# A change to a kernel

A Trainium2 kernel in raw Bass. Each change is traced through the code before it is run; then its result is given, and at the end why.

## The inputs

From the reference program:

~~~python
D_MODEL = 1024
BATCH = 1
SEQ = 512
DEPTH = 2
GRID_W = 64
CTX_LEN = 256
HEAD_DIM = 64
GROUP_W = D_MODEL // 4
N_HEADS = GROUP_W // HEAD_DIM
N_KV_HEADS = N_HEADS // 2
GQ = N_HEADS // N_KV_HEADS
KV_W = N_KV_HEADS * HEAD_DIM
IN_W = 5 * GROUP_W + 2 * (GROUP_W + 2 * KV_W)
SHORT_CONV = 3
CONF_CONV = 31
WINDOW = 128
Q_BLOCK = 128
N_EXPERTS = 16
EXPERT_FF = D_MODEL
CAPACITY_FACTOR = 2
ROPE_THETA = 10000.0
EPS = 1e-6
DEPTH_2 = 1
GDN_HEADS = 4
GDN_HEAD_DIM = 128
GDN_WIDTH = GDN_HEADS * GDN_HEAD_DIM
CONV_WIDTH = 4
CHUNK = 64
SWA_HEADS = 8
SWA_HEAD_DIM = 64
SWA_WIDTH = SWA_HEADS * SWA_HEAD_DIM
DILATED_CONFIGS = ((128, 1), (512, 4), (2048, 16))
BAND_BLOCK = 128
MIX_WIDTH = GDN_WIDTH + SWA_WIDTH
IN_SIZES = (3 * GDN_WIDTH, GDN_WIDTH, GDN_HEADS, GDN_HEADS, SWA_WIDTH, SWA_WIDTH, SWA_WIDTH)
IN_COLS = sum(IN_SIZES)
IN_SPLITS = tuple(int(c) for c in np.cumsum(IN_SIZES)[:-1])
D_FF = 2816
FFN_CONV_WIDTH = 3
RMS_EPS = 1e-6
L2_EPS = 1e-6
def setup_inputs(seed=0):
    out = dict(first_inputs(seed))
    for name, value in second_inputs(seed + 1).items():
        if name != "x":
            out[name + "_2"] = value
    return out
def setup_inputs(seed=0):
    import zlib
    import numpy as np
    out = dict(_drawn_inputs(seed))
    spreads = {}
    factors = {'ada_b': 2.932,
     'norm1_g': 6.313,
     'norm2_g': 6.537,
     'conv_b_b': 64.0,
     'conv_ln_g': 200.0,
     'conv_ln_b': 200.0,
     'sink': 8.0,
     'q_norm_g': 57.565,
     'k_norm_g': 179.969,
     'final_g': 4.461,
     'ln1_2': 3.564,
     'gdn_norm_2': 6.349,
     'ln2_2': 11.122,
     'ln_f_2': 21.485}
    for name, (base, spread) in spreads.items():
        noise = np.random.default_rng([zlib.crc32(name.encode()), seed]).standard_normal(out[name].shape)
        drawn = base * np.exp(spread * noise) if base else spread * noise
        out[name] = __import__('jax').numpy.asarray(drawn.astype(out[name].dtype))
    for name, factor in factors.items():
        out[name] = (out[name] * factor).astype(out[name].dtype)
    return out
~~~

## The kernel

This version passes the check below. Parts that the changes do not touch are left out, as marked.

~~~python
import numpy as np
import concourse.bass as bass
from concourse import mybir
from contextlib import ExitStack
F32 = mybir.dt.float32
F32R = mybir.dt.float32r
U32 = mybir.dt.uint32
ALU = mybir.AluOpType
ACT = mybir.ActivationFunctionType
AX = mybir.AxisListType
D = 1024
# ... lines 12 to 18 stand in the diff
V_C, V_CC = 0, 8
V_L = 16
V_ADA, V_N1, V_N2, V_CA, V_CB, V_CBB, V_LG, V_LB, V_LN = 0, 48, 56, 64, 70, 132, 134, 136, 138
V_LN1, V_LN2, V_CQ, V_FC = V_L + 2 * V_LN, V_L + 2 * V_LN + 8, V_L + 2 * V_LN + 16, V_L + 2 * V_LN + 64
NVEC = V_FC + 66
R_GDN, R_SINK, R_QK = 0, 128, 136
NROW = R_QK + 768
C_ID, C_ONE, C_MP, C_MN, C_IOTA, C_ROPE, C_LEV, C_CAU = 0, 128, 256, 384, 512, 576, 1088, 1984
C_TOK = 2112
BG_W = 36
NCONST = C_TOK + 6
# ... lines 30 to 50 left out
class Ring:
    def __init__(self, slots, freed):
        self.slots, self.freed, self.i = slots, freed, -1
    def take(self, *free):
        self.i += 1
        k, before = self.slots[self.i % len(self.slots)], {}
# ... lines 57 to 60 left out
        return k, [(done.sem, n) for done, n in before.items()]
def shaped(mem, off, dims):
    n = int(np.prod(dims))
    assert off + n <= mem.shape[1], (off, n)
    v = mem[:, off:off + n]
    if len(dims) == 1:
        return v
# ... lines 68 to 77 stand in the diff
        for k0, nj, c0, cw in halves:
            ld = dict(name=name, lead=lead, row=row + 128 * k0, col=col + c0, nj=nj, cw=cw, at=laid.get(name, 0),
# ... lines 80 to 93 stand in the diff
        for u in units:
            add("ada_w", (l,), 0, 8, u * 512, 512, "raw")
    ada(0, range(4))
    for l in range(2):
        first, start = len(loads), len(steps)
        for c0, cw in ((768, 512), (0, 512), (512, 256)):
            add("w_in", (l,), 0, 8, c0, cw, "f")
        for c0 in (1280, 1792):
# ... lines 102 to 107 left out
        for half in (0, 512):
            add("w_out", (l,), 0, 8, half, 512, "k")
        for e in range(17):
# ... lines 111 to 117 left out
            if e == 0:
                wide = len(loads) - (4 if l else 5)
# ... lines 120 to 122 left out
        for ld in loads[wide:]:
            ld["slots"] = (7, 8, 9, 4, 5, 6, 10, 0, 1, 2, 3) if l else (4, 5, 6, 8, 3, 12, 13, 9, 11, 1, 2, 0)
        for ld in loads[wide - (4 if l else 3):]:
            ld["expert"] = True
        if l == 0:
            last = len(loads)
# ... lines 129 to 131 left out
    for c0 in (0, 512, 1024):
        add("w_in2", (), 0, 8, c0, 512, "f")
    add("w_bg2", (), 0, 8, 0, BG_W, "f")
    for c0 in (2056, 2568):
        add("w_in2", (), 0, 8, c0, 512, "f")
    add("w_in2", (), 0, 8, 3080, 512, "k")
    add("w_in2", (), 0, 8, 1536, 512, "k")
    third, mix = len(loads), len(steps)
# ... lines 140 to 161 stand in the diff
        layer = ld["lead"][0] if "expert" in ld else layer
        if k >= NRING and (k, layer) not in fresh and not k in (4, 5, 6, 10):
            fresh.add((k, layer))
            ld["fresh"] = layer
        last[k] = ld
        for st in ld["steps"]:
# ... lines 168 to 177 stand in the diff
    ahead, done = [], 0
    for used in range(len(steps)):
        now = []
# ... lines 181 to 187 stand in the diff
                break
# ... lines 189 to 195 stand in the diff
    return (max(0, t - 1), min(4, t + 2)) if m == 0 else (0, 4)
def groups(m, t, h):
    b0, b1 = span(m, t)
    return (2 * (b1 - b0 + 2) + 3) // 4
def attention_plan(l, need_ctx):
    T = 6
    items = [(m, t, h) for m in range(2) for t in range(T if need_ctx else 4) for h in (0, 2, 1, 3)]
    parts = [0, 1] if need_ctx else [0]
    units = [(0, u) for u in range(4, 12)] + [(1, u) for u in EARLY] if need_ctx else []
    plan, keys, now = [], [], [0]
# ... lines 206 to 253 left out
    pairs = len(items) // 2
# ... lines 255 to 309 left out
    for _ in later:
# ... lines 311 to 313 left out
    parts = (0, 1) if need_ctx else (0,)
# ... lines 315 to 317 left out
def experts_plan(need_ctx):
    T = 6 if need_ctx else 4
    plan, late, work = [], [], []
    picked, routed, sent, done, given, spreads = set(), set(), [], {}, set(), set()
# ... lines 322 to 372 left out
        for half in range(2):
# ... lines 374 to 387 left out
        for _ in range((2, 0)[q] if need_ctx else (0, 2)[q]):
# ... lines 389 to 433 left out
    plan = []
# ... lines 435 to 488 left out
def program(nc, vecs, rows, frow, heads, consts, hconst, bias, x, ctxt, ada_w, w_in, w_out, router,
            w_gate, w_up, w_down, w_in2, w_bg2, w_out2, w_gate2, w_up2, w_down2, out):
    with ExitStack() as es:
# ... lines 492 to 495 left out
        VEC = sb("VEC", 128, NVEC)
        ROW = sb("ROW", 128, NROW)
        CON = sb("CON", 128, NCONST)
        RT_W = sb("ROUTER", 128, 2, 8, 32)
        X = sb("X", 128, 6, D)
        RING = sb("RING", 128, NRING, 2048)
        with nc.sbuf_tensor("WHL", [128, 2, NQ, 1024], F32R) as WHL:
            WH, WL = WHL[:, 0, :, :], WHL[:, 1, :, :]
        WIDE = sb("WIDE", 128, 3, 2048)
# ... lines 505 to 514 left out
        with nc.sbuf_tensor("AS", [128, 15360], F32R) as AS:
            pass
        AR = sb("AR", 128, 15360)
        with nc.sbuf_tensor("RR", [128, 12288], F32R) as RR:
            pass
        RF = sb("RF", 128, 12288)
        VECY, TM0, TM1 = sb("VECY", 128, 1024)[:, :], sb("TM0", 128, 512)[:, :], sb("TM1", 128, 512)[:, :]
# ... lines 522 to 531 left out
        weights_in = [sem(f"weights_in{i}") for i in range(NRING + 11)]
        P, A, V, G = Done(pe), Done(act), Done(dve), Done(pool)
        N_CONSTS = 16 * 3
        def ar(off, *dims):
            return shaped(AR, off, dims)
        def rf(off, *dims):
            return shaped(RF, off, dims)
        def asp(off, *dims):
# ... lines 540 to 546 stand in the diff
            n = ld["nj"] * ld["cw"]
            return weights_at[ld["name"]][ld["at"]:ld["at"] + 128 * n].rearrange("(p n) -> p n", n=n)
        def landing(ld):
            if ld["slot"] < NRING:
                b = RING[:, ld["slot"], :]
            elif ld["slot"] == NRING:
                b = X[:, 4:6, :].rearrange("p a b -> p (a b)")
            elif ld["slot"] < NRING + 4:
                b = WIDE[:, ld["slot"] - NRING - 1, :]
            else:
                b = (rf(8192, 2048), rf(10240, 2048), ar(4096, 2048), rf(6144, 2048), ar(2048, 2048),
                     *(X[:, t:t + 2, :].rearrange("p a b -> p (a b)") for t in (0, 2)))[ld["slot"] - NRING - 4]
            return b[:, 0:ld["nj"] * ld["cw"]]
        def load_buffer(ld):
# ... lines 561 to 568 stand in the diff
            return PS[:, 512 * k[0]:512 * k[-1] + 512]
        def score(l, i, wl):
# ... lines 571 to 582 left out
        AB, CH, UB, SG = ar(6144, 2, 768), ar(7680, 2, 768), ar(9216, 2, 768), ar(10752, 2, 768)
# ... lines 584 to 634 left out
        HTH2, HTL2 = rr(0, 8, 512), rr(4096, 8, 512)
# ... lines 636 to 645 left out
        WF, XS = WIDE[:, :, :].rearrange("p a b -> p (a b)"), X[:, 4:6, :].rearrange("p a b -> p (a b)")
# ... lines 647 to 656 left out
        RW, NWT = ar(8192, 4, 4, 128), ar(6144, 4, 512)
        ST, VNS, OS = AT[:, 0, :], [AT[:, 1, :], AT[:, 2, :]], [AT[:, 3, :], CMS[0]]
        YAT = rf(2048, 4, 512)
        YH2 = [asp(512 * j, 512) for j in range(4)] + [rr(8192 + 512 * j, 512) for j in range(4)]
# ... lines 661 to 675 stand in the diff
                            ).then_inc(tokens_in[t // 2], 16)
            e.dma_start(X[:, 4:6, :], ctxt.rearrange("(t p) d -> p t d", p=128)).then_inc(tokens_in[2], 16)
            for ld in loads:
                if "consts" in ld:
                    e.dma_start(CON[:, C_MP:NCONST], consts[:, C_MP:NCONST]).then_inc(consts_in, 16)
                    e.dma_start(ROW[:, :], rows.to_broadcast([128, NROW])).then_inc(consts_in, 16)
# ... lines 682 to 699 left out
                if ld["after"] is not None:
                    e.wait_ge(pe, P["w", ld["after"]])
                if ld["before"] is not None:
                    for st in ld["before"]["steps"]:
                        if st["raw"]:
                            e.wait_ge(pe, P["w", st["i"]])
                        elif st["pool"]:
# ... lines 707 to 712 stand in the diff
                        e.wait_ge(sums_out, 16 * 6)
                    elif layer == 0 and ld["slot"] in (9, 11):
# ... lines 715 to 718 left out
                    elif ld["slot"] != NRING:
                        e.wait_ge(pe, P["pv", 1, 31])
                e.dma_start(landing(ld), in_dram(ld)).then_inc(weights_in[ld["slot"]], 16)
            for t in range(4):
                e.wait_ge(dve, V["out", t])
                e.dma_start(out[128 * t:128 * t + 128, :], HN3[:, t, :]).then_inc(stored, 16)
            e.wait_ge(stored, 64)
        def tensor(e):
            todo, freed = iter(steps), {}
            every = Ring([(i,) for i in range(8)], freed)
            def bank(ring, key, *free):
                k, before = ring.take(*free)
                for s, n in before:
                    e.wait_ge(s, n)
                where[key] = k
                return held(*key)
            def weights():
                st = next(todo)
                if st["raw"]:
                    ld = loads[st["load"]]
                    e.wait_ge(weights_in[ld["slot"]], 16 * ld["n"])
                    return st, load_buffer(ld), None
                if st["pool"]:
                    e.wait_ge(pool, G["lo", st["i"]])
                else:
                    e.wait_ge(dve, V["lo", st["i"]])
                return (st, *halves(st))
# ... lines 746 to 750 left out
            def ada(ring, l, u, q):
# ... lines 752 to 759 left out
                st, w, _ = weights()
# ... lines 761 to 763 left out
            def turn_tiles(hn, key, name, free, features=range(8), tiles=range(4)):
                if tiles[0] == 0:
                    for j in features:
                        bank(every, name(j), free(j))
                for t in tiles:
                    e.wait_ge(dve, V["hn", key, t])
                    for j in features:
                        ins = e.transpose(held(*name(j))[:, 128 * t:128 * t + 128], hn[:, t, 128 * j:128 * j + 128], IDN)
                        if t == 3:
                            ins.then_inc(pe, P(name(j)))
# ... lines 774 to 780 left out
            def project(l, need_ctx):
                parts = [(0, 0, 512)] + ([(1, 512, 256)] if need_ctx else [])
# ... lines 783 to 949 left out
            def route(l, need_ctx):
                T = 6 if need_ctx else 4
# ... lines 952 to 992 left out
                def tokens(a, xs, st, w, begin, end):
                    for i in range(4):
                        j, r = st["k0"] + i, 64 * (i % 2)
                        ins = e.matmul(a[r:r + 64, :], xs[:, j, 0:64], w[:, i, :], start=begin and i < 2, stop=end and i > 1)
                    return ins
# ... lines 998 to 1097 left out
            def columns(names, fresh=None, ring=every):
                for c, name in enumerate(names):
                    st, h, lo = weights()
                    o = bank(ring, name[1], (name[0], name[1]))
                    for j in range(8):
                        if c == 0 and fresh is not None:
                            e.wait_ge(dve, V[fresh, j])
                        e.matmul(o, h[:, j, :], HTH2[:, j, :], start=j == 0, stop=False)
                        e.matmul(o, h[:, j, :], HTL2[:, j, :], start=False, stop=False)
                        ins = e.matmul(o, lo[:, j, :], HTH2[:, j, :], start=False, stop=j == 7)
                    ins.then_inc(pe, P(("w", st["i"]), name[1]))
            def tokens(ring, name, on, k, n, hi, lo_, nt=4, steps=1, only=None, held_steps=None):
                held_steps = held_steps or [weights() for _ in range(steps)]
                for t in range(nt) if only is None else (only,):
                    if n == 0:
                        bank(ring, (*name, t), (on, (*name, t)))
                    o, z = held(*name, t), slice(128 * t, 128 * t + 128)
                    for m, (st, h, lo) in enumerate(held_steps):
                        for i in range(2):
                            j = n + 2 * m + i
                            e.matmul(o, hi(j)[:, z], h[:, i, :], start=j == 0, stop=False)
                            e.matmul(o, hi(j)[:, z], lo[:, i, :], start=False, stop=False)
                            ins = e.matmul(o, lo_(j)[:, z], h[:, i, :], start=False, stop=j == k - 1)
                        names = [(*name, t)] if n + 2 * m == k - 2 else []
                        if t == nt - 1:
                            ins.then_inc(pe, P(("w", st["i"]), *names))
                        elif names:
                            ins.then_inc(pe, P(*names))
# ... lines 1126 to 1314 left out
            st, h, lo = weights()
            o = bank(every, ("bg",), (A, ("beta",)), (V, ("graw",)))
            for j in range(8):
                for n, (w, x_) in enumerate(((h, HTH2), (h, HTL2), (lo, HTH2))):
# ... lines 1319 to 1322 left out
            for half in range(2):
                for n in range(4 * (1 - half), 8 - 4 * half, 2):
# ... lines 1325 to 1344 stand in the diff
                for st in next(todo):
                    if st["raw"]:
# ... lines 1347 to 1361 stand in the diff
                elif q == 2:
# ... lines 1363 to 1365 left out
                    e.activation(ROW4, held("ada", l, u), ACT.Copy).then_inc(act, A(("adarow", l, u)))
            def preload(fn, c):
                e.activation(SM[0:1, c:c + 1], CON[0:1, C_ONE:C_ONE + 1], fn)
            def square(dst, key, t, src, c):
                e.activation(dst, src[:, t, :], ACT.Square, accum_out=SM[:, c + t:c + t + 1]).then_inc(act, A(("ss", key, t)))
            def root(key, t, c):
                e.wait_ge(dve, V["ms", key, t])
                e.activation(SM[:, c + t:c + t + 1], SM[:, c + t:c + t + 1], ACT.Sqrt).then_inc(act, A(("rms", key, t)))
            def normalise(dst, key, ready, first=0):
                for t, (sm, n) in enumerate(ready, first):
                    e.wait_ge(sm, n)
                    square(dst[:, t, :], key, t, X, 0)
                    if t > first:
                        root(key, t - 1, 6)
                root(key, first + len(ready) - 1, 6)
# ... lines 1381 to 1395 left out
            def project(l, need_ctx):
                parts = [(0, 0, 512)] + ([(1, 512, 256)] if need_ctx else [])
# ... lines 1398 to 1548 left out
            def route(l, need_ctx):
                T = 6 if need_ctx else 4
# ... lines 1551 to 1648 left out
            def tokens(k):
                for n in range(0, k, 2):
                    weights()
            def columns(names, fin):
                for name in names:
                    weights()
                    fin(name)
# ... lines 1656 to 1802 left out
            for l in range(2):
                need_ctx = l == 0
                T = 6 if need_ctx else 4
# ... lines 1806 to 1854 left out
            e.activation(AZ, AZ, ACT.Exp, scale=-1.0).then_inc(act, A(("gexp",)))
# ... lines 1856 to 1859 left out
            tokens(8)
            tokens(6)
            preload(ACT.Sqrt, 504)
            normalise(HN3, "2c", [(dve, V["mix2", 1, t]) for t in range(4)])
# ... lines 1864 to 1900 stand in the diff
                    weights()
# ... lines 1902 to 1918 left out
            def mean_square(key, t, c=0):
                e.wait_ge(act, A["ss", key, t])
                e.tensor_scalar(SM[:, 6 + t:7 + t], SM[:, t:t + 1], 1.0 / D, EPS, ALU.mult, ALU.add).then_inc(dve, V(("ms", key, t)))
            def scaled(dst, key, t, gain=None):
                rs = SM[:, 6 + t:7 + t]
                e.wait_ge(act, A["rms", key, t])
# ... lines 1925 to 1939 left out
            def normalise(dst, key, n):
                for t in range(n):
                    mean_square(key, t)
                    if t:
                        scaled(dst, key, t - 1)
                scaled(dst, key, n - 1)
# ... lines 1946 to 1951 left out
            def project(l, need_ctx):
                parts = [(0, 0, 512)] + ([(1, 512, 256)] if need_ctx else [])
# ... lines 1954 to 1956 left out
                def convolve_some():
                    for s, tap in pieces[:each]:
                        t0, n = ((0, 512), (512, 256))[s]
# ... lines 1960 to 1967 left out
                        else:
                            j, i = tap
                            d, w = j - 15, vb + V_CB + 2 * j + i
                            lo, hi = max(0, -d), min(n, n - d)
# ... lines 1972 to 2208 left out
            def route(l, need_ctx):
                T = 6 if need_ctx else 4
# ... lines 2211 to 2220 left out
                    e.tensor_copy(PARTS[:, 512:768], held("parts", l, 1)[:, 0:256]).then_inc(dve, V(("parts", l, 1)))
# ... lines 2222 to 2254 left out
                e.tensor_tensor(PO[both, :], PO[both, :], MK[both, :], ALU.mult).then_inc(dve, V(("places", l)))
# ... lines 2256 to 2379 left out
            def tokens(name, k, residual=False, key=None, gain=None, later=0):
                for n in range(0, k - 2 * later, 2):
                    weights()
                if residual:
                    for t in range(4):
                        z = slice(512 * name[-1], 512 * name[-1] + 512)
                        e.wait_ge(pe, P[(*name, t)])
                        e.tensor_tensor(X[:, t, z], held(*name, t), X[:, t, z], ALU.add).then_inc(dve, V((*name, t)))
                        if key and name[-1]:
                            if gain is not None and t == 2:
                                e.wait_ge(rows_in, 32)
                            behind(HN3, key, t, 3, gain)
                for _ in range(later):
                    weights()
# ... lines 2394 to 2484 left out
                        e.tensor_tensor(AT[:, h, :], held("kk", h), WS[h], ALU.mult).then_inc(dve, V(("kkd", h)))
# ... lines 2486 to 2564 left out
            for l in range(2):
                need_ctx = l == 0
                T = 6 if need_ctx else 4
# ... lines 2568 to 2633 left out
            e.tensor_tensor_scan(GR, RESET, GR, 0.0, ALU.mult, ALU.add).then_inc(dve, V(("g",)))
            between()
# ... lines 2636 to 2673 stand in the diff
                rt, src = RTD[t], QKV[:, t, 512 + 64 * h0:512 + 384]
                sv = src.rearrange("p (h d) -> p h d", d=64)
# ... lines 2676 to 2679 left out
                e.tensor_tensor(sv, sv, SSD[:, t, h0:6].unsqueeze(2).to_broadcast([128, 6 - h0, 64]), ALU.mult
                                ).then_inc(pool, G())
                e.wait_ge(pool, G.n)
                e.tensor_tensor(src, src, ROW[:, R_QK + 384 * l + 64 * h0:R_QK + 384 * l + 384], ALU.mult
                                ).then_inc(pool, G())
                e.wait_ge(pool, G.n)
                if t < 4:
                    co = C_ROPE + 128 * t
                    cos = CON[:, co:co + 64].unsqueeze(1).to_broadcast([128, 6, 64])
                    e.tensor_tensor(T1.rearrange("p (h d) -> p h d", d=64), sv, cos, ALU.mult).then_inc(pool, G())
# ... lines 2690 to 2692 left out
                    for b_ in range(2):
                        for a_ in range(2):
                            sn = n5[:, a_, b_, :].unsqueeze(1).to_broadcast([128, 6, 16])
                            e.tensor_tensor(o5[:, :, a_, b_, :], s5[:, :, a_, 1 - b_, :], sn, ALU.mult).then_inc(pool, G())
                e.wait_ge(pool, G.n)
# ... lines 2698 to 2711 left out
            for l in range(2):
                need_ctx = l == 0
                nt = 6 if need_ctx else 4
# ... lines 2715 to 2765 left out
            for what, *k in plan2:
                if what in ("col", "tok", "early"):
                    weights()
                elif what == "values":
# ... lines 2770 to 2772 left out
                    e.tensor_tensor(VTOK[:, t, :, :], VTOK[:, t, :, :], by_token(BC, t), ALU.mult).then_inc(pool, G())
                elif what == "keys":
                    t, = k
                    e.wait_ge(act, A["tok", t, 4])
                    e.tensor_tensor(RW[:, t, :, :], KTOK[:, t, :, :], by_token(BC, t), ALU.mult).then_inc(pool, G())
                    e.wait_ge(pool, G.n)
                    e.wait_ge(act, A["eg",])
                    e.tensor_tensor(RW[:, t, :, :], RW[:, t, :, :], by_token(EG, t), ALU.mult).then_inc(pool, G(("rw", t)))
                elif what == "kdec":
                    t, = k
                    e.wait_ge(act, A["kdc",])
                    e.tensor_tensor(KTOK[:, t, :, :], KTOK[:, t, :, :], by_token(KDC, t), ALU.mult).then_inc(pool, G(("kdec", t)))
                elif what == "causal":
# ... lines 2786 to 2788 left out
                    e.tensor_tensor(d3, d3, cau, ALU.mult).then_inc(pool, G(("causal", h)))
                elif what == "mask":
                    n, h = k
                    mk = CON[:, C_LEV + 128 * n:C_LEV + 128 * n + 128].unsqueeze(1).to_broadcast([128, 4, 128])
                    if n == 1:
                        e.wait_ge(dve, V["qdec", h])
                    else:
                        e.wait_ge(pe, P["cm", n - 1, h])
# ... lines 2797 to 2803 stand in the diff
            done.again()
        block = es.enter_context(nc.Block())
        @block.sync
        def _(e):
            sync(e)
        @block.tensor
        def _(e):
            tensor(e)
        @block.scalar
        def _(e):
            scalar(e)
        @block.vector
        def _(e):
            vector(e)
        @block.gpsimd
        def _(e):
# ... lines 2820 to 2861 left out
def as_loaded(weights):
    loads, size = weight_steps()[0], {}
    for ld in loads:
        size[ld["name"]] = ld["at"] + 128 * ld["nj"] * ld["cw"]
    out = {name: np.empty(size[name], np.float32) for name in weights}
    for ld in loads:
        nj, cw, name = ld["nj"], ld["cw"], ld["name"]
# ... lines 2869 to 2917 left out
~~~

## The check

Each version is built for the chip and then run in the instruction-level simulator with its race detector on. The run must end, and the outputs must be finite and agree with the reference within bounds. A version can fail by a data race, a semaphore race, a deadlock, NaN or inf, wrong values, a read of memory that it has not written, or a refusal by the build. The simulator fills memory that was never written with NaN and refuses most reads of bytes that still belong to an earlier tile.

## Change 1, to the kernel above

~~~diff
--- before.py
+++ after.py
@@ -12,7 +12,8 @@
 NRING = 3
 NQ = 3
 LOOK = 2
-FFN = ((0, 1536), (1536, 2816))
+FFN = ((0, 8), (8, 16), (16, 22))
+SEVEN = (1, 2, 6, 5, 7, 3, 4)
 COLUMNS = (6, 7, 8, 9, 0, 1, 2, 3, 4, 5)
 NEG = -1.0e30
 EPS = 1e-6
@@ -68,10 +69,27 @@
     names = "abcd"[:len(dims)]
     return v.rearrange(f"p ({' '.join(names)}) -> p {' '.join(names)}", **dict(zip(names[1:], dims[1:])))
 EARLY, LATE = (0, 1, 2, 3, 7, 8, 9, 10, 11), (4, 5, 6)
+def ffn_plan():
+    plan = []
+    for part, (t0, t1) in enumerate(FFN):
+        for u in range(t0 // 2, t1 // 2):
+            plan += [("w",), ("gate", 2 * u), ("sum", u, 1), ("sum", u, 2), ("conv", 2 * u)]
+            if u == 0:
+                plan += [("other",), ("operand", 6), ("operand", 5)]
+            plan += [("silu", 2 * u), ("w",), ("gate", 2 * u + 1), ("sum", u, 3), ("sum", u, 4), ("conv", 2 * u + 1)]
+            if u == 0:
+                plan += [("operand", 7), ("operand", 4)]
+            for p in SEVEN:
+                plan += [("w",), ("product", u, p)]
+                plan += {1: [("E", u)], 2: [("silu", 2 * u + 1)], 6: [("U2", u), ("C11", u)], 7: [("UB", u), ("C22", u)],
+                         4: [("UC", u), ("gu", u)]}.get(p, [])
+            plan += [("gh", u), ("gl", u)]
+        plan += [("down", part, 0), ("down", part, 1)]
+    return plan
 def weight_steps():
     loads, steps, laid = [], [], {}
     def add(name, lead, row, nk, col, w, mode):
-        if mode == "f":
+        if mode in "fu":
             halves = [(0, 8, c, min(256, w - c)) for c in range(0, w, 256)]
         else:
             halves = [(k, min(4, nk - k), 0, w) for k in range(0, nk, 4)]
@@ -80,14 +98,20 @@
                       steps=[], slots=(0, 1, 2))
             laid[name] = ld["at"] + 128 * nj * cw
             loads.append(ld)
-            if mode == "raw":
+            sums = {}
+            if mode == "u":
+                k_, c_ = {1: 0, 2: 4, 4: 4}, {1: 0, 2: 0, 4: 128}
+                sums = dict(enumerate({1: 0, 2: 0, 4: 0, 5: 1, 6: 2, 7: 3, 3: 4}[p] for p in SEVEN))
+                parts = [((slice(k_.get(p, 0), k_.get(p, 0) + 4), slice(c_.get(p, 0), c_.get(p, 0) + 128)), 0, 4, 0) for p in SEVEN]
+            elif mode == "raw":
                 parts = [(None, k0, nj, 0)]
             elif mode == "f":
                 parts = [((slice(0, 8), slice(c, min(c + 128, cw))), 0, 8, c0 + c) for c in range(0, cw, 128)]
             else:
                 parts = [((slice(j, j + 2), slice(0, cw)), k0 + j, 2, 0) for j in range(0, nj, 2)]
-            for part, kk, n, cc in parts:
-                st = dict(i=len(steps), load=len(loads) - 1, raw=mode == "raw", part=part, k0=kk, n=n, c0=cc)
+            for m, (part, kk, n, cc) in enumerate(parts):
+                st = dict(i=len(steps), load=len(loads) - 1, raw=mode == "raw", part=part, k0=kk, n=n, c0=cc, sum=sums.get(m, 0),
+                          single=mode == "u", low=mode == "u" and m in (1, 6) or mode == "f" and cc % 256 == 128)
                 ld["steps"].append(st)
                 steps.append(st)
     def ada(l, units):
@@ -140,22 +164,24 @@
     for half in (0, 512):
         for k0 in (512, 0) if half == 0 else (0, 512):
             add("w_out2", (), k0, 4, half, 512, "k")
-    for r0, r1 in FFN:
-        for c0 in range(r0, r1, 512):
-            for wt in ("w_gate2", "w_up2"):
-                add(wt, (), 0, 8, c0, min(512, r1 - c0), "f")
+    last_block, ffn = len(loads), len(steps)
+    for t0, t1 in FFN:
+        for u in range(t0 // 2, t1 // 2):
+            add("w_gate2", (), 0, 8, 256 * u, 256, "f")
+            add("w_up2", (), 0, 8, 256 * u, 256, "u")
+            loads[-1]["unit"] = u
         for half in (0, 512):
-            add("w_down2", (), r0, (r1 - r0) // 128, half, 512, "k")
-    for ld in loads[third:]:
-        ld["slots"] = (0, 1, 2, 3)
+            add("w_down2", (), 128 * t0, t1 - t0, half, 512, "k")
+    for n, ld in enumerate(loads[third:]):
+        ld["slots"] = (0, 1, 2, 3) if n < last_block - third else (0, 1, 2)
     for st in steps[mix:mix + LOOK + 1]:
         st["behind"] = True
     turn, slots, last, count = -1, (), {}, {}
-    q, last_q, nq, wide, split = -1, {}, 0, None, None
+    q, last_q, nq, wide, split = 0, {}, 0, None, None
     layer, fresh = None, set()
     for ld in loads:
         new = ld["slots"] != slots and slots[:3] != ld["slots"][:3]
-        turn, slots = (0 if new or ld is loads[third] else turn + 1), ld["slots"]
+        turn, slots = (0 if new or ld is loads[third] or ld is loads[last_block] else turn + 1), ld["slots"]
         k = slots[turn % len(slots)]
         count[k] = count.get(k, 0) + 1
         ld.update(slot=k, n=count[k], before=last.get(k), after=split if k in (4, 5, 6, 10) else None)
@@ -168,10 +194,12 @@
             if st["raw"]:
                 wide = st["i"] if k in (4, 5, 6) or "expert" in ld and layer == 0 else wide
                 continue
-            q = (q + 1) % NQ
-            st.update(q=q, after=wide, before=last_q.get(q), pool=nq % 2 == 1)
-            split, last_q[q] = st["i"], st
-            nq += 1
+            q = (q if st["single"] else q + q % 2) % (2 * NQ)
+            mine = (q,) if st["single"] else (q, q + 1)
+            st.update(q=q, after=wide, before=max((last_q[h] for h in mine if h in last_q), key=lambda b: b["i"], default=None),
+                      pool=st["low"] if "unit" in ld or ld["name"] == "w_gate2" else nq % 2 == 1)
+            last_q.update({h: st for h in mine})
+            split, q, nq = st["i"], q + len(mine), nq + 1
     next(ld for ld in loads if ld["slot"] == NRING)["rows"] = True
     next(ld for ld in loads if ld["slot"] == NRING and ld["lead"][0])["sums"] = True
     next(ld for ld in loads[third:] if ld["slot"] == NRING)["scratch"] = True
@@ -181,7 +209,7 @@
         if used in (start, mix):
             ahead.append(steps[used:used + LOOK + 1])
             done = used + LOOK + 1
-        while done < len(steps) and done <= used + LOOK:
+        while done < len(steps) and (done <= used + LOOK if done < ffn else steps[done]["before"]["i"] < used):
             if used < mix <= done:
                 break
             if not steps[done]["raw"] and steps[done]["after"] is not None and used <= steps[done]["after"]:
@@ -189,7 +217,8 @@
             now.append(steps[done])
             done += 1
         ahead.append(now)
-    return loads, steps, ahead
+    n = len(ahead) - (len(steps) - ffn)
+    return loads, steps, ahead, ahead[:n] + [[]] + ahead[n:-1]
 def span(m, t):
     if t >= 4:
         return 0, 0
@@ -540,7 +569,7 @@
             return shaped(AS, off, dims)
         def rr(off, *dims):
             return shaped(RR, off, dims)
-        loads, steps, ahead = weight_steps()
+        loads, steps, ahead, low_ahead = weight_steps()
         weights_at = dict(ada_w=ada_w, w_in=w_in, w_out=w_out, w_gate=w_gate, w_up=w_up, w_down=w_down, w_in2=w_in2, w_bg2=w_bg2,
                           w_out2=w_out2, w_gate2=w_gate2, w_up2=w_up2, w_down2=w_down2)
         def in_dram(ld):
@@ -561,8 +590,12 @@
             return landing(ld).rearrange("p (j n) -> p j n", j=ld["nj"])
         def halves(st):
             nj, cw = st["n"], st["part"][1].stop - st["part"][1].start
-            h, lo = WH[:, st["q"], 0:nj * cw], WL[:, st["q"], 0:nj * cw]
+            z = slice(512 * st["q"], 512 * st["q"] + nj * cw)
+            h, lo = (w[:, :, :].rearrange("p a b -> p (a b)")[:, z] for w in (WH, WL))
             return h.rearrange("p (j n) -> p j n", j=nj), lo.rearrange("p (j n) -> p j n", j=nj)
+        def unsplit(st):
+            js, cs = st["part"]
+            return SUMS[st["sum"] - 1] if st["sum"] else load_buffer(loads[st["load"]])[:, js, cs]
         where = {}
         def held(*key):
             k = where.get(key, (0,))
@@ -661,15 +694,21 @@
         YL2 = [asp(4096 + 512 * j, 512) for j in range(4)] + [rr(10240 + 512 * j, 512) for j in range(4)]
         plan2 = second_plan()
         HN3 = ar(11264, 4, 1024)
-        GH, GL = asp(0, 12, 512), asp(6144, 12, 512)
-        GS = [ar(12288 + 512 * i, 512) for i in range(6)]
+        GH, GL = asp(0, 8, 512), asp(4096, 8, 512)
+        GS = [ar(8192 + 1024 * i, 1024) for i in range(3)]
+        XF = ar(0, 8, 512)
+        R11, R12, R21, R22 = (XF[:, 4 * k:4 * k + 4, 256 * t:256 * t + 256] for k in range(2) for t in range(2))
+        TQ = {p: ar(4096 + 1024 * n, 4, 256) for n, p in enumerate((5, 6, 7, 4))}
+        OTHER = {5: (RR, 8192), 6: (RR, 10240), 7: (AS, 11264), 4: (AS, 13312)}
+        OPERAND = {p: tuple(shaped(t, o + 1024 * n, (4, 256)) for n in range(2)) for p, (t, o) in OTHER.items()}
+        OPERAND.update({p: tuple(t[:, 4 * k:4 * k + 4, 256 * h:256 * h + 256] for t in (HTH2, HTL2))
+                        for p, k, h in ((1, 0, 0), (2, 1, 0), (3, 1, 1))})
+        SUMS = [shaped(XS, 512 * i, (4, 128)) for i in range(4)]
+        E1, Q = TM0[:, 0:256], CON[:, C_MP:C_MP + 1792]
+        Q_U2, Q_U4, Q_UB = Q[:, 1024:1280], Q[:, 1280:1536], Q[:, 1280:1792]
+        plan3 = ffn_plan()
         heads2 = [(h, qt) for h in range(8) for qt in range(4)]
         tiles4 = [slice(128 * t, 128 * t + 128) for t in range(4)]
-        def ffn_plan():
-            for part, (r0, r1) in enumerate(FFN):
-                for c0 in range(r0, r1, 512):
-                    nt = min(4, (r1 - c0) // 128)
-                    yield part, r0, [(c0 // 128 + c, (c0 - r0) // 128 + c) for c in range(nt)]
         def sync(e):
             for t in (0, 2):
                 e.dma_start(X[:, t:t + 2, :], x[128 * t:128 * t + 256, :].rearrange("(t p) d -> p t d", p=128)
@@ -707,6 +746,8 @@
                             e.wait_ge(pool, G["lo", st["i"]])
                         else:
                             e.wait_ge(dve, V["lo", st["i"]])
+                    if "unit" in ld["before"]:
+                        e.wait_ge(pool, G["sum", ld["before"]["unit"], 4])
                 if "fresh" in ld:
                     layer = ld["fresh"]
                     if layer == 0 and ld["slot"] in (3, 12, 13):
@@ -1325,20 +1366,38 @@
                     turn = 4 * (1 - half)
                     tokens(every, ("mix2", half), V, 8, n, lambda j: YH2[(j + turn) % 8], lambda j: YL2[(j + turn) % 8])
             tokens(every, ("mix2", 1), V, 8, 4, lambda j: YH2[j], lambda j: YL2[j], 4, 2)
-            turn_tiles(HN3, "2c", lambda j: ("x3T", j), lambda j: (V, ("x3T", j)))
-            for part, r0, pairs in ffn_plan():
-                columns([(V, ("gate", f)) for f, _ in pairs], "x3T")
-                columns([(V, ("gu", f)) for f, _ in pairs])
-                if pairs[-1][0] == FFN[part][1] // 128 - 1:
-                    nf = (FFN[part][1] - r0) // 128
-                    for half in range(2):
-                        last = 4 * (part == half == 1)
-                        for n in range(0, nf - last, 2):
-                            if half == 0:
-                                e.wait_ge(dve, V["gl", r0 // 128 + n + 1])
-                            tokens(every, ("down2", part, half), V, nf, n, lambda j: GH[:, j, :], lambda j: GL[:, j, :])
-                        if last:
-                            tokens(every, ("down2", part, half), V, nf, nf - 4, lambda j: GH[:, j, :], lambda j: GL[:, j, :], 4, 2)
+            turn_tiles(HN3, "2c", lambda j: ("x3T", j), lambda j: (A, ("xf", j)) if j > 1 else (V, ("x3T", j)))
+            places = {1: ("p1", 0), 2: ("pa", 0), 6: ("pa", 256), 5: ("pb", 0), 7: ("pb", 256), 3: ("pc", 0), 4: ("pc", 256)}
+            frees = {1: (A, "E"), 2: (V, "C11"), 5: (V, "C22"), 3: (V, "UC")}
+            for what, *k in plan3:
+                if what == "gate":
+                    columns([(V, ("gate", k[0]))], "x3T" if k[0] == 0 else None)
+                elif what == "product":
+                    u, p = k
+                    st, h, lo = weights()
+                    name, c0 = places[p]
+                    if p in frees:
+                        on, done = frees[p]
+                        bank(every, (name, u), (on, (done, u)))
+                    o = held(name, u)[:, c0:c0 + 256]
+                    if u == 0 and p > 3:
+                        e.wait_ge(dve, V["operand", p])
+                    xh, xl = OPERAND[p]
+                    for j in range(4):
+                        e.matmul(o, h[:, j, :], xh[:, j, :], start=j == 0, stop=False)
+                        e.matmul(o, h[:, j, :], xl[:, j, :], start=False, stop=False)
+                        ins = e.matmul(o, lo[:, j, :], xh[:, j, :], start=False, stop=j == 3)
+                    ins.then_inc(pe, P(("w", st["i"]), ("product", u, p)))
+                elif what == "down":
+                    part, half = k
+                    t0, t1 = FFN[part]
+                    last = 4 * (half and part + 1 == len(FFN))
+                    for n in range(0, t1 - t0 - last, 2):
+                        if half == 0:
+                            e.wait_ge(dve, V["gl", (t0 + n) // 2])
+                        tokens(every, ("down2", part, half), V, t1 - t0, n, lambda j: GH[:, j, :], lambda j: GL[:, j, :])
+                    if last:
+                        tokens(every, ("down2", part, half), V, t1 - t0, t1 - t0 - 4, lambda j: GH[:, j, :], lambda j: GL[:, j, :], 4, 2)
         def scalar(e):
             todo = iter(ahead)
             def weights():
@@ -1347,15 +1406,17 @@
                         continue
                     ld = loads[st["load"]]
                     h, _ = halves(st)
-                    js, cs = st["part"]
                     if st["before"] is not None:
                         e.wait_ge(pe, P["w", st["before"]["i"]])
                     if st["after"] is not None:
                         e.wait_ge(pe, P["w", st["after"]])
                     if "behind" in st:
                         e.wait_ge(dve, V["y2", 7])
-                    e.wait_ge(weights_in[ld["slot"]], 16 * ld["n"])
-                    e.activation(h, load_buffer(ld)[:, js, cs], ACT.Copy).then_inc(act, A(("hi", st["i"])))
+                    if st["sum"]:
+                        e.wait_ge(pool, G["sum", ld["unit"], st["sum"]])
+                    else:
+                        e.wait_ge(weights_in[ld["slot"]], 16 * ld["n"])
+                    e.activation(h, unsplit(st), ACT.Copy).then_inc(act, A(("hi", st["i"])))
             def ada(l, u, q):
                 if q < 2:
                     weights()
@@ -1864,37 +1925,52 @@
             tokens(2)
             e.dma_start(VECY, frow[1:2, :].to_broadcast([128, D])).then_inc(rows_in, 16)
             split2(HTH2, "x3T", V_LN2)
+            for j in range(2, 8):
+                e.wait_ge(dve, V["x3T", j])
+                e.activation(XF[:, j, :], held("x3T", j), ACT.Copy, scale=VEC[:, V_LN2 + j:V_LN2 + j + 1]).then_inc(act, A(("xf", j)))
             preload(ACT.Silu, 504)
-            slot = 0
-            for part, r0, pairs in ffn_plan():
-                for n, (f, _) in enumerate(pairs):
+            for what, *k in plan3:
+                if what == "w":
                     weights()
-                    g_ = GS[(slot + n) % 6]
+                elif what == "down":
+                    tokens(FFN[k[0]][1] - FFN[k[0]][0])
+                elif what == "operand":
+                    p, = k
+                    if p in (5, 6):
+                        e.wait_ge(pool, G["other", p])
+                    else:
+                        e.wait_ge(dve, V["other", p])
+                    e.activation(OPERAND[p][0], TQ[p], ACT.Copy).then_inc(act, A(("operand", p)))
+                elif what == "E":
+                    u, = k
+                    e.wait_ge(pe, P["product", u, 1])
+                    if u:
+                        e.wait_ge(dve, V["C11", u - 1])
+                    e.activation(E1, held("p1", u)[:, 0:256], ACT.Copy).then_inc(act, A(("E", u)))
+                elif what == "silu":
+                    f, = k
+                    g_ = GS[f // 2 % 3][:, 512 * (f % 2):512 * (f % 2) + 512]
                     e.wait_ge(dve, V["gate", f])
                     e.activation(g_, g_, ACT.Silu).then_inc(act, A(("gsilu", f)))
-                for n, (f, fl) in enumerate(pairs):
-                    weights()
-                    e.wait_ge(dve, V["gu", f])
-                    if part and f == FFN[1][0] // 128:
-                        e.wait_ge(pe, P["down2", 0, 1, 3])
-                    e.activation(GH[:, fl, :], GS[(slot + n) % 6], ACT.Copy).then_inc(act, A(("gh", f)))
-                slot += len(pairs)
-                if pairs[-1][0] == FFN[part][1] // 128 - 1:
-                    nf = (FFN[part][1] - r0) // 128
-                    for half in range(2):
-                        tokens(nf)
+                elif what == "gh":
+                    u, = k
+                    part = next(n for n, (t0, t1) in enumerate(FFN) if 2 * u < t1)
+                    fl = 2 * u - FFN[part][0]
+                    e.wait_ge(dve, V["gu", u])
+                    if part and fl == 0:
+                        e.wait_ge(pe, P["down2", part - 1, 1, 3])
+                    e.activation(GH[:, fl:fl + 2, :], GS[u % 3].rearrange("p (a b) -> p a b", a=2), ACT.Copy).then_inc(act, A(("gh", u)))
             preload(ACT.Sqrt, 504)
-            normalise(HN3, "2d", [(dve, V["down2", 1, 1, t]) for t in range(4)])
+            normalise(HN3, "2d", [(dve, V["down2", 2, 1, t]) for t in range(4)])
         def vector(e):
-            todo = iter(ahead)
+            todo = iter(low_ahead)
             def weights():
                 for st in next(todo):
                     if st["raw"] or st["pool"]:
                         continue
                     h, lo = halves(st)
-                    js, cs = st["part"]
                     e.wait_ge(act, A["hi", st["i"]])
-                    e.tensor_tensor(lo, load_buffer(loads[st["load"]])[:, js, cs], h.bitcast(F32), ALU.subtract
+                    e.tensor_tensor(lo, unsplit(st), h.bitcast(F32), ALU.subtract
                                     ).then_inc(dve, V(("lo", st["i"])))
             def ada(l, u, q):
                 if q < 2:
@@ -2636,38 +2712,74 @@
             for half in range(2):
                 tokens(("mix2", half), 8, True, "2c", None, half)
             split2(HTH2, HTL2, "x3T", V_LN2)
-            slot = 0
-            for part, r0, pairs in ffn_plan():
-                for n, (f, _) in enumerate(pairs):
+            for what, *k in plan3:
+                if what == "w":
                     weights()
-                    g_ = GS[(slot + n) % 6]
+                elif what == "down":
+                    part, half = k
+                    tokens(("down2", part, half), FFN[part][1] - FFN[part][0], True, "2d" if part + 1 == len(FFN) else None, VECY)
+                elif what == "conv":
+                    f, = k
+                    g_ = GS[f // 2 % 3][:, 512 * (f % 2):512 * (f % 2) + 512]
                     e.wait_ge(pe, P["gate", f])
-                    e.wait_ge(dve, V.n)
                     convolve(g_, ("gate", f), 3, lambda j: VEC[:, V_FC + 22 * j + f:V_FC + 22 * j + f + 1])
-                for n, (f, fl) in enumerate(pairs):
-                    weights()
-                    g_ = GS[(slot + n) % 6]
-                    e.wait_ge(pe, P["gu", f])
-                    e.wait_ge(act, A["gsilu", f])
-                    e.tensor_tensor(g_, held("gu", f), g_, ALU.mult).then_inc(dve, V(("gu", f)))
-                    e.wait_ge(act, A["gh", f])
-                    e.tensor_tensor(GL[:, fl, :], g_, GH[:, fl, :].bitcast(F32), ALU.subtract).then_inc(dve, V(("gl", f)))
-                slot += len(pairs)
-                if pairs[-1][0] == FFN[part][1] // 128 - 1:
-                    nf = (FFN[part][1] - r0) // 128
-                    for half in range(2):
-                        tokens(("down2", part, half), nf, True, "2d" if part else None, VECY)
+                elif what == "other":
+                    e.wait_ge(pool, G["other", 6])
+                    e.wait_ge(act, A["xf", 7])
+                    e.tensor_tensor(TQ[7], R22, R12, ALU.subtract).then_inc(dve, V(("other", 7)))
+                    e.tensor_tensor(TQ[4], R21, TQ[6], ALU.subtract).then_inc(dve, V(("other", 4)))
+                elif what == "operand":
+                    p, = k
+                    e.wait_ge(act, A["operand", p])
+                    e.tensor_tensor(OPERAND[p][1], TQ[p], OPERAND[p][0].bitcast(F32), ALU.subtract).then_inc(dve, V(("operand", p)))
+                elif what == "C11":
+                    u, = k
+                    e.wait_ge(pe, P["product", u, 6])
+                    e.wait_ge(act, A["E", u])
+                    if u:
+                        e.wait_ge(dve, V["gu", u - 1])
+                    e.tensor_tensor(Q[:, 0:256], held("pa", u)[:, 0:256], E1, ALU.add).then_inc(dve, V(("C11", u)))
+                elif what == "U2":
+                    u, = k
+                    e.wait_ge(pe, P["product", u, 6])
+                    e.wait_ge(act, A["E", u])
+                    e.tensor_tensor(Q_U2, held("pa", u)[:, 256:512], E1, ALU.add).then_inc(dve, V(("U2", u)))
+                elif what == "UB":
+                    u, = k
+                    e.wait_ge(pe, P["product", u, 7])
+                    e.wait_ge(dve, V["U2", u])
+                    e.tensor_tensor(Q_UB.rearrange("p (a b) -> p a b", a=2), held("pb", u).rearrange("p (a b) -> p a b", a=2),
+                                    Q_U2.unsqueeze(1).to_broadcast([128, 2, 256]), ALU.add).then_inc(dve, V(("UB", u)))
+                elif what == "C22":
+                    u, = k
+                    e.wait_ge(dve, V["UB", u])
+                    e.tensor_tensor(Q[:, 768:1024], held("pb", u)[:, 256:512], Q_U4, ALU.add).then_inc(dve, V(("C22", u)))
+                elif what == "UC":
+                    u, = k
+                    e.wait_ge(pe, P["product", u, 4])
+                    e.tensor_tensor(Q[:, 256:768], held("pc", u), Q_UB, ALU.add).then_inc(dve, V(("UC", u)))
+                elif what == "gu":
+                    u, = k
+                    e.wait_ge(act, A["gsilu", 2 * u + 1])
+                    e.wait_ge(dve, V["UC", u])
+                    e.tensor_tensor(GS[u % 3], Q[:, 0:1024], GS[u % 3], ALU.mult).then_inc(dve, V(("gu", u)))
+                elif what == "gl":
+                    u, = k
+                    part = next(n for n, (t0, t1) in enumerate(FFN) if 2 * u < t1)
+                    fl = 2 * u - FFN[part][0]
+                    e.wait_ge(act, A["gh", u])
+                    e.tensor_tensor(GL[:, fl:fl + 2, :], GS[u % 3].rearrange("p (a b) -> p a b", a=2), GH[:, fl:fl + 2, :].bitcast(F32),
+                                    ALU.subtract).then_inc(dve, V(("gl", u)))
         def gpsimd(e):
-            todo = iter(ahead)
+            todo = iter(low_ahead)
             def weights(n=1):
                 for _ in range(n):
                     for st in next(todo):
                         if st["raw"] or not st["pool"]:
                             continue
                         h, lo = halves(st)
-                        js, cs = st["part"]
                         e.wait_ge(act, A["hi", st["i"]])
-                        e.tensor_tensor(lo, load_buffer(loads[st["load"]])[:, js, cs], h.bitcast(F32), ALU.subtract
+                        e.tensor_tensor(lo, unsplit(st), h.bitcast(F32), ALU.subtract
                                         ).then_inc(pool, G(("lo", st["i"])))
             def turn(l, t, need_ctx):
                 h0 = 0 if (t < 4 or need_ctx) else 4
@@ -2797,7 +2909,42 @@
                     e.tensor_tensor(CMS[h].rearrange("p (t i) -> p t i", i=128),
                                     AT[:, h, :].rearrange("p (t i) -> p t i", i=128), mk, ALU.mult
                                     ).then_inc(pool, G(("cm", n, h)))
-            weights(8 + 44 + 2 * 6 + 2 * 5)
+            weights(8)
+            of_unit = {ld["unit"]: ld for ld in loads if "unit" in ld}
+            def low_done(st):
+                if st["pool"]:
+                    e.wait_ge(pool, G["lo", st["i"]])
+                else:
+                    e.wait_ge(dve, V["lo", st["i"]])
+            for st in [ld for ld in loads if ld["slot"] == NRING][-1]["steps"]:
+                low_done(st)
+            for j in range(2):
+                e.wait_ge(dve, V["x3T", j])
+                e.tensor_tensor(XF[:, j, :], HTH2[:, j, :].bitcast(F32), HTL2[:, j, :].bitcast(F32), ALU.add).then_inc(pool, G(("xf", j)))
+            e.wait_ge(act, A["xf", 3])
+            e.wait_ge(pool, G["xf", 1])
+            e.tensor_tensor(TQ[5], R12, R11, ALU.subtract).then_inc(pool, G(("other", 5)))
+            e.wait_ge(act, A["xf", 7])
+            e.wait_ge(pool, G["other", 5])
+            e.tensor_tensor(TQ[6], R22, TQ[5], ALU.subtract).then_inc(pool, G(("other", 6)))
+            for what, *k in plan3:
+                if what == "w":
+                    weights()
+                elif what == "down":
+                    weights((FFN[k[0]][1] - FFN[k[0]][0]) // 2)
+                elif what == "sum":
+                    u, i = k
+                    ld = of_unit[u]
+                    b = load_buffer(ld)
+                    l11, l21, l12, l22 = (b[:, 4 * k_:4 * k_ + 4, 128 * f:128 * f + 128] for k_ in range(2) for f in range(2))
+                    o, a, c, op = ((SUMS[0], l21, l22, ALU.add), (SUMS[1], SUMS[0], l11, ALU.subtract),
+                                   (SUMS[2], l11, l21, ALU.subtract), (SUMS[3], l12, SUMS[1], ALU.subtract))[i - 1]
+                    e.wait_ge(weights_in[ld["slot"]], 16 * ld["n"])
+                    if u:
+                        low_done(next(st for st in of_unit[u - 1]["steps"] if st["sum"] == i))
+                    if i in (2, 4):
+                        e.wait_ge(pool, G["sum", u, i // 2])
+                    e.tensor_tensor(o, a, c, op).then_inc(pool, G(("sum", u, i)))
         for engine in (sync, tensor, scalar, vector, gpsimd):
             engine(Counting())
         for done in (P, A, V, G):
~~~

### Trace

1. Hunks in order.
 - `FFN` becomes tile ranges (0,8),(8,16),(16,22), and `SEVEN` is new.
 - `ffn_plan` becomes one shared list.
 - `add` gains mode "u": seven single steps of 4x128 per load, with `sum`, `single` and `low`.
 - The last-block loads pair `w_gate2` ("f") with `w_up2` ("u"), on slots 0 to 2.
 - `q` now counts half slots of 512 columns in WH/WL (six).
 - `ahead` follows buffer release, and `low_ahead` is shifted by one.
 - `halves`, `unsplit` and the new views XF, TQ, OPERAND, SUMS, E1, Q and GS are defined.
 - sync gains a wait on sum 4.
 - tensor, scalar, vector and gpsimd get new FFN loops.

2. The identity comes first. Let the weight quarters be l11, l21, l12, l22, with k as the first half and f as the column tile: the comprehension runs k_ outer and f inner, so the order is (k0,f0), (k0,f1), (k1,f0), (k1,f1). With A=W^T, A11=(k0,f0), A21=(k0,f1), A12=(k1,f0), A22=(k1,f1), the names match. S1=A21+A22, S2=S1-A11, S3=A11-A21, S4=A12-S2. These are Winograd's sums. R11, R12, R21, R22 are (k,t), so T1=R12-R11 (5), T2=R22-T1 (6), T3=R22-R12 (7), and R21-T2 (4, the negative of T4).

3. Products: p1=A11R11, p2=A12R21, p3=S4·R22, p4=A22·(R21-T2), p5=S1T1, p6=S2T2, p7=S3T3. In `add`, p=4 takes k_=4, c_=128, which is A22; the sum map gives 5→1, 6→2, 7→3, 3→4. C11=p1+p2. U2=p1+p6. UB is [p5,p7]+U2, so U4=U2+p5 and U3=U2+p7. C22=U3+p5 and C12=U4+p3. C21=U3-A22·T4 with T4=T2-R21, which is U3+p4. All match.

4. Layout of Q: `Q_UB=Q[:,1280:1792]`, so Q_U4=1280:1536 holds p5+U2 and 1536:1792 holds p7+U2. C22 adds `pb[256:512]` (p7) to Q_U4, giving U2+p5+p7, which is right. UC writes Q[256:768] as pc[0:256] (p3)+U4=C12 and pc[256:512] (p4)+U3=C21. Q[0:1024] is then C11, C12, C21, C22: tile 2u over 512 tokens, then tile 2u+1. GS has the same order.

5. Bank keys. Per unit the order is 1,2,6,5,7,3,4: p1 bank, pa (2,6), pb (5,7), pc (3,4). `held(name,u)[:,c0:c0+256]` puts p6 in the same bank as p2. Each product starts with start=True at j==0; the first flag of p6 clears bits of the bank, but p2 is complete by then and its data stay. Does VectorE read pa's p2 while TensorE writes p6? C11 waits for `product u 6`, so no. For pb, UB waits for product 7. For pc, UC waits for product 4. The bank frees are p1 by E, pa by C11, pb by C22, pc by UC. U2 also reads pa, and its order matters: the plan has U2 before C11 on the same queue, and ScalarE/VectorE queues are strict FIFO, so C11's increment follows U2. C22 likewise follows UB. In SEVEN's dictionary, 2 gives silu and 6 gives U2, C11.

6. Write hazards in Q. U2 of unit u writes Q_U2, read by UB of u-1. C11 waits for gu u-1 but U2 precedes it. V increments run in order. Does U2 wait for UB u-1? It waits on P(product u 6). The V counter has also been observed: E waits for C11 u-1 only, but the `gate` conv carries V waits, and Q_U2's earlier reader UB u-1 precedes C22 u-1 and UC u-1. Tensor's product(u,6) comes after columns whose `lo` waits on V go past it, so PE has observed V far beyond UB u-1. UB u overwrites Q_U4, read by C22 and UC of u-1; its own wait on V U2 u covers both, since U2 u comes after them on the vector engine. C22 writes Q[768:1024], read by gu u-1; C11 u waited for that, and the same engine waited. UC likewise. Q rows 256:2048 of CON held the constants C_MP..C_CAU, 1792 wide, ending at 2048 inside C_CAU (1984 to 2112); the causal and mask uses lie before plan2's end, and C11 at u=0 depends on products behind mix2. This closes.

7. E1 is TM0. Does `convolve` use TM0 or TM1? Its body is left out. The removed line is `e.wait_ge(dve, V.n)` before convolve in the FFN loop. Convolve writes g_ in GS[f//2%3], whose earlier reader is gl of u-3 and gh of u-3. With three GS slots, conv(2u) on the vector engine overwrites what gl(u-3) read. The removed wait ordered it on the same engine. Remaining: gate 2u on PE; weights on PE wait V of `lo` for later steps, issued after gl(u-3), hence ordered through P. GS at 8192 to 11264, HN3 at 11264 to 15360: disjoint. GS lies over RW (8192) and CH/UB of earlier stages, consumed before mix2.

8. XF=ar(0,8,512) covers 0 to 4096 and TQ covers 4096 to 8192. Slots 12 and above (`ar(4096)`, `ar(2048)`) serve the layer-0 experts. AT lives at an unseen place, and NWT at 6144; XF is written after x3T, by which time mix2 is done. AS and RR: OTHER uses RR 8192 to 12288, where YH2[4..7] and YL2[4..7] sit, read by mix2 matmuls; the operand writes depend on x3T, which follows all mix2 through normalise. AS 11264 to 15360 aliases AR's name only in size, since AS is a separate tensor. GH/GL sit at asp 0 to 8192, disjoint from OTHER at 11264.

9. SUMS sit in XS=X[:,4:6,:], slot NRING=3. Slots (0,1,2,3) serve third loads before last_block, and slot 3 is no longer used in the FFN. Gpsimd writes SUMS[0] after `low_done` for the last slot-3 load's steps, whose lo follows hi, so both readers are finished. Units later: `low_done` of the step with sum i of u-1; lo waits on hi, so both readers are covered. SUMS[0] is also read by sum 2 (own engine, earlier, incremented); SUMS[1] is read by sum 4 of u-1. Sum 2 of u writes SUMS[1] after waiting sum 1 of u, and G counts past sum 4 u-1. Sum 1 of u writing SUMS[0], read by sum 2 of u-1: sum 3 and 4 come after sum 2, and waits for `G["sum",u-1,2]` occur for i=4. Closed.

10. Pool/low: in the u load, m=1 (p2) and m=6 (p4) are low → pool; the rest are vector. For `f`, cc%256==128 is low, so gate 2u+1 is pool. Sync's `before` wait handles raw loads of sums: slot reuse waits for lo of each step plus G sum 4. Sum 3 reads l11, l21 before sum 4 on Pool. G sum 4's wait covers the earlier ones only if Pool cores finish in order, and each core runs its share in order, so that holds.

11. Deadlock: `ahead` emits steps[done] while its `before` index is below `used`. Steps at each used: six halves. Gate step is 8x128=1024 columns, two halves, aligned by `q + q%2`; then seven singles. Unit 0 from q=4: gates at 4,0; singles 2,3,4,5,0,1,2; next gate q=3→4. p4 at half 2, gate at 4,0, then 2,3,.. repeating. Half-3 holders: p2 in each unit of part 0. The down steps are 2x512=1024, two halves. At step `used`, is its own `hi` already issued? Step s needs before(s) < used, with used ≤ s; at used=before+1 ≤ s it is emitted. So it is always issued by its own time. Scalar waits P of before < used, which PE reaches using lo already emitted: low_ahead is shifted by one, so lo of steps emitted at call c runs at call c+1. A step emitted at used=s itself has its lo at call s+1.

12. When is a step emitted exactly at its own call? Only if before = s-1. The three-deep layout gives before at least several back: gate at 4 takes the later of the halves 4,5 (p6, p5), with p7, p3, p4 between. Lo for step s then lands by call s at latest. The last entry `ahead[n:-1]` drops ahead[-1], empty by then. The inserted `[]` keeps the lengths equal.

13. Cross-engine cycle on sums: Pool does sum 1 and 2 after the first "w" of the unit, sums 3 and 4 after the second. `hi` of p5 waits sum 1 of u; p6 sum 2. Order after p1, p2: third u step is p6, hi emitted at used just past the holder of half 4, which is gate 2u: index g. p6's before is gate 2u (g), so it is emitted at call g+1, the second "w". Scalar then waits sum 2, which Pool issues after its first w. Pool's sum 2 for u≥1 waits lo of p6 of u-1, done by Vector. p5's before is also g, so it is emitted there too, needing sum 1. p7 and p3 (halves 0,1) have before gate 2u+1 (g+1), emitted at call g+2 (p1's w); sums 3 and 4 come earlier on Pool, after call g+1. No cycle there. At the boundary after down, alignment stays: half 3 after p4 skips to 4, and downs take 4,0,2; part 0 has 4 steps per half, 8 in all, leaving q=2. Then p6 on half 2, before gate 2u, the same pattern. The next gate after q=1→2 is again 2. This holds.

14. Vector's initial "other": TQ7 waits G other 6, which Pool does before plan3, needing xf 2..7 on Scalar, done before plan3. Vector reads R22/R12 with A xf 7 seen. TQ4 reads R21 rows 4..7 and TQ6. Tensor product(0,p) for p>3 waits V operand. Operand 7 and 4 on Scalar wait V other. Operands 6 and 5 on Vector come after conv(0); Scalar issues its copies after weights and before silu(0). No cycle appears.

15. Pool before plan3: `weights(8)`, then low_done of the last slot-3 load, whose steps precede ffn; these complete with mix2 calls. The Pool iterator consumed the same number of calls, including the inserted empty entry at ahead[n], the first FFN call. HTH2 on Pool is read with x3T waited. XF j=0,1 equals hi+lo, and Scalar scales j=2..7 from PSUM while Vector reads the same `x3T` bank in split2: Scalar waits V x3T j, so it is ordered after. The turn_tiles free on A xf for j>1 is right.

16. Bank at u=0: eight x3T banks, then gate 0 takes the bank of x3T 0, and p1 that of x3T 2, freed by xf 2. The ring has 8 entries, four per unit plus two gates; `Ring.take` carries the waits. GH writes wait for the prior part's down; GL rests on gh. The operand "gu" waits gsilu 2u+1, but 2u only through A's order, fine.

17. Precision: Winograd operands are hi/lo split. The riskiest access is U2 over Q_U2 without a direct V wait, closed by PE's later `lo` waits before `product u 6`. The printed lines show no fault, and the forecast is a pass, with residual risk in unseen lines of convolve and split2.

Verdict before the run: it passes the check (chance of passing: 70 in 100).

### Result

The version passed the check. It also gave the right result on a Trainium2 chip.

## Why change 1 passed

A near version failed with a data race:

~~~text
RaceCondition: Single-core race (core 0)
READ(AR) without proper synchronization with prior op WRITE(AR) which is Pool instruction #251, but this READ is only synchronized with Pool instructions through #249.
Prior Instruction I-24740 :  PL TensorTensor wait:S[dve_done]>=2321 out=[dt.float32@AR_set:[[15360, 128], [1, 512]]] in=[dt.float32@RR_set:[[12288, 128], [1, 512]], dt.float32@RR_set+4096:[[12288, 128], [1, 512]]] op=AluOpType.add  update:S[pool_done]++1
[cut]
~~~

From that version to this one:

~~~diff
--- before.py
+++ after.py
@@ -2725,7 +2725,7 @@
                     convolve(g_, ("gate", f), 3, lambda j: VEC[:, V_FC + 22 * j + f:V_FC + 22 * j + f + 1])
                 elif what == "other":
+                    e.wait_ge(pool, G["other", 6])
                     e.wait_ge(act, A["xf", 7])
                     e.tensor_tensor(TQ[7], R22, R12, ALU.subtract).then_inc(dve, V(("other", 7)))
-                    e.wait_ge(pool, G["other", 6])
                     e.tensor_tensor(TQ[4], R21, TQ[6], ALU.subtract).then_inc(dve, V(("other", 4)))
                 elif what == "operand":
~~~

The tightest place is the vector engine's `other` step. `TQ[7]` is `R22 - R12`, and both are slices of `XF[:, 4:8, ...]` and `XF[:, 0:4, ...]`. R12 is k=0, t=1, so it covers tiles j=0 to 3 of XF. Tiles 2 to 7 are written by ScalarE and covered by `e.wait_ge(act, A["xf", 7])`. Tiles 0 and 1 are written by Pool, from `HTH2` plus `HTL2`, and the ScalarE wait says nothing about them.

The line that keeps it right is `e.wait_ge(pool, G["other", 6])`, standing before the `TQ[7]` subtraction. Pool adds ("other", 6) after `e.wait_ge(pool, G["other", 5])`, and the ("other", 5) step comes after `e.wait_ge(pool, G["xf", 1])`, so that wait covers both Pool writes of XF.

In the near version the same wait stood after the `TQ[7]` subtraction. The message shows a Pool add of two RR operands at offsets 0 and 4096 into AR at offset 0, 512 wide: the j=0 write of XF. The read was synchronized with Pool only through #249, while the write is #251. The reader is not named, but the `TQ[7]` subtraction is the only instruction that the moved wait newly precedes, and it reads tile 0 through R12. The rule, from the message: a read must be ordered after the write's own completion.

The trace in hindsight. The forecast was right, but the deciding wait got half a sentence. Step 14 says "Vector's initial "other": TQ7 waits G other 6", which is true of the code, yet it then explains the reads only by "Vector reads R22/R12 with A xf 7 seen". A xf 7 covers tiles 2 to 7 alone; tiles 0 and 1, which R12 includes, come from Pool and rest on G other 6. The trace never says so.

Step 13's "part 0 has 4 steps per half, 8 in all" is sound: 8 tiles in pairs, two halves.

Step 8 misnames the slots: by `landing`, `ar(4096)` is slot 9 and `ar(2048)` is slot 11, slots 12 and 13 are tiles of X, and the slot list for layer 1 holds slot 9 too. Step 8 is also wrong to call AS a separate tensor: its `with` block closes, which frees it, before `AR` of the same size is made, so by the printed allocation order the two share bytes. GH and GL then lie over XF and TQ; `gh` of unit 0 is still ordered, because it waits for `gu`, which follows product 4, and product 4 waits for the last operand.

Step 7 rested on the left-out body of `convolve`. The pass settles the doubts of steps 6, 7 and 17 for the simulator, and the given chip result was right as well.

To carry over. When a change builds one buffer from two engines' writes, check that each reader is ordered after both writers' writes before its first read, taking the slice's full index range, and that a needed wait stands above that read rather than below it.
